# A change to a kernel

A Trainium2 kernel in Tile. Each change is traced through the code before it is run; then its result is given, and at the end why.

## The inputs

From the reference program:

~~~python
D_MODEL = 1024
BATCH = 1
SEQ = 256
DEPTH = 1
CHUNK = 64
Q_BLOCK = 128
HG_HEADS = 8
HG_DK = 128
HG_DV = D_MODEL // HG_HEADS
HG_KW = HG_HEADS * HG_DK
HG_VW = HG_HEADS * HG_DV
FOX_HEADS = 8
FOX_DH = 128
FOX_W = FOX_HEADS * FOX_DH
MEM_LEN = 256
MEM_HEADS = 4
MEM_DH = D_MODEL // MEM_HEADS
D_FF = 2816
N_BRANCH = 2
EPS = 1e-6
IN_SPLITS = [HG_KW, HG_KW, HG_VW, HG_VW, FOX_W, FOX_W, FOX_W, FOX_HEADS, N_BRANCH * D_MODEL]
IN_COLS = sum(IN_SPLITS)
IN_OFFSETS = list(np.cumsum(IN_SPLITS)[:-1])
kernel_name = "hgrn2_fox_macaron_sandwich_hybrid"
_drawn_inputs = setup_inputs
def setup_inputs(seed: int = 0) -> dict:
    key = jax.random.key(seed)
    ks = iter(jax.random.split(key, 40))
    f32 = jnp.float32
    def w(shape, fan_in):
        return jax.random.normal(next(ks), shape, f32) * (fan_in ** -0.5)
    def gain(shape):
        return 1.0 + 0.05 * jax.random.normal(next(ks), shape, f32)
    L, D = DEPTH, D_MODEL
    return {
        "x": jax.random.normal(next(ks), (BATCH, SEQ, D), f32),
        "mem": jax.random.normal(next(ks), (BATCH, MEM_LEN, D), f32),
        "ffn1_pre_g": gain((L, D)),
        "ffn1_w_in": w((L, D, 2 * D_FF), D),
        "ffn1_w_down": w((L, D_FF, D), D_FF),
        "ffn1_post_g": gain((L, D)),
        "mix_pre_g": gain((L, D)),
        "w_in": w((L, D, IN_COLS), D),
        "hg_lb_logits": 0.5 * jax.random.normal(next(ks), (L + 1, HG_HEADS, HG_DK), f32),
        "hg_norm_g": gain((L, HG_VW)),
        "fox_f_bias": 1.0 + 0.5 * jax.random.normal(next(ks), (L, FOX_HEADS), f32),
        "w_branch_a": w((L, HG_VW, D), HG_VW),
        "w_branch_b": w((L, FOX_W, D), FOX_W),
        "b_gate": 0.02 * jax.random.normal(next(ks), (L, N_BRANCH * D), f32),
        "w_out": w((L, D, D), D),
        "mix_post_g": gain((L, D)),
        "mem_pre_g": gain((L, D)),
        "mem_kv_g": gain((L, D)),
        "w_mq": w((L, D, D), D),
        "w_mkv": w((L, D, 2 * D), D),
        "w_mo": w((L, D, D), D),
        "mem_post_g": gain((L, D)),
        "ffn2_pre_g": gain((L, D)),
        "ffn2_w_in": w((L, D, 2 * D_FF), D),
        "ffn2_w_down": w((L, D_FF, D), D_FF),
        "ffn2_post_g": gain((L, D)),
    }
def setup_inputs(seed=0):
    import zlib
    import numpy as np
    out = dict(_drawn_inputs(seed))
    spreads = {}
    factors = {'b_gate': 8.0, 'ffn2_pre_g': 2.951, 'ffn2_post_g': 4.199}
    for name, (base, spread) in spreads.items():
        noise = np.random.default_rng([zlib.crc32(name.encode()), seed]).standard_normal(out[name].shape)
        drawn = base * np.exp(spread * noise) if base else spread * noise
        out[name] = __import__('jax').numpy.asarray(drawn.astype(out[name].dtype))
    for name, factor in factors.items():
        out[name] = (out[name] * factor).astype(out[name].dtype)
    return out
~~~

## The kernel

This version passes the check below. Parts that the changes do not touch are left out, as marked.

~~~python
import math
from contextlib import ExitStack, contextmanager
import concourse.bass as bass
import concourse.tile as tile
from concourse import mybir
from concourse.masks import make_identity
from concourse._compat import with_exitstack
F32 = mybir.dt.float32
F32R = mybir.dt.float32r
I32 = mybir.dt.int32
AF = mybir.ActivationFunctionType
ALU = mybir.AluOpType
AX = mybir.AxisListType
P = 128
D = 1024
T = 256
KB = D // P
D_FF = 2816
FC = 256
GF = 344
NFF = D_FF // FC
EPS = 1e-6
SC_RSTD = 0.375
BIG = 1e30
LEVELS = (0, 1, 2, 4, 8, 16, 32)
STAG = 3
L_ACT = 21
L_F1 = 24
L_IA = 36
L_WO = 28
L_MK = 108
L_MO = 21
L_F2 = 44
L_OA = 20
F_T = (8, 26)
F_O = (27, 42)
L_Y = 16
M_O = (24, 36)
R_AT = (18, 52, 86, 120, 160, 206, 252, 298, 344)
WARM = 8
X_AT = 11
QUADS_1 = (4, 6, 9)
QUADS_2 = (3, 5, 7, 9)
SUMS_AT = (
# ... lines 45 to 47 left out
TO_GATES = 4
L_LAST = 12
_ORDER = [
# ... lines 51 to 56 left out
_AT = {}
# ... lines 58 to 61 left out
N_UNITS = _n
@with_exitstack
def block_kernel(ctx: ExitStack, tc: tile.TileContext, wts, head_in, gf_in, x_in, mem_in, memT_in, cols, rows, fbias, masks, out):
    nc = tc.nc
    V, S, G, PE = nc.vector, nc.scalar, nc.gpsimd, nc.tensor
    cp = ctx.enter_context(tc.tile_pool(name="consts", bufs=1))
    wp = ctx.enter_context(tc.tile_pool(name="weights", bufs=4))
    mp = ctx.enter_context(tc.tile_pool(name="data", bufs=20))
    sp = ctx.enter_context(tc.tile_pool(name="small", bufs=8))
    dp = ctx.enter_context(tc.tile_pool(name="dram", bufs=1, space=bass.MemoryType.DRAM))
    pp = ctx.enter_context(tc.tile_pool(name="psum", bufs=2, space=bass.MemoryType.PSUM))
    log = []
    def MM(*args, **kw):
        log.append(PE.matmul(*args, **kw).ins)
    @contextmanager
    def after(i):
        with tc.high_priority(), tc.issue_after(log[min(i, len(log) - 1)]):
            yield
    count = [0]
    def nm(s):
        count[0] += 1
        return f"{s}_{count[0]}"
    def m4(shape, dt=F32, n="m"):
        return mp.tile(shape, dt, tag="m4", name=nm(n))
    def s1(n=1, dt=F32, name="s"):
        return sp.tile([P, n], dt, tag=f"s{n}", name=nm(name), bufs=16)
    def acc():
        return pp.tile([P, 512], F32, tag="acc", name=nm("acc"), bufs=4)
    def mm():
        return pp.tile([P, 512], F32, tag="mm", name=nm("mm"), bufs=2)
    def trp():
        return pp.tile([P, 512], F32, tag="tr", name=nm("tr"), bufs=2)
    cache = {}
    loads = []
    def parts_of():
        return [wp.tile([P, D], F32R, tag=t, name=nm(t), bufs=8) for t in ("hi", "lo")]
    def load_split(src, n=512):
        raw = wp.tile([P, D], F32, tag="raw", name=nm("raw"), bufs=5)
        hi, lo = parts_of()
        r, h, l = raw, hi, lo
        if n < 512:
            r, h, l = (p.rearrange("p (k n) -> p k n", k=2)[:, :, :n] for p in (raw, hi, lo))
        loads.append(nc.sync.dma_start(r, src).ins)
        S.copy(h, r)
        V.tensor_tensor(out=l, in0=r, in1=h.bitcast(F32), op=ALU.subtract)
        return hi, lo
    def unit(name, i):
        u = _AT[name] + i
        if u not in cache:
            cache[u] = load_split(wts[u - 4])
        return cache[u]
    def chunk(name, c):
        return [unit(name, 4 * c + i) for i in range(4)]
    def blk(units, kb, n=512):
        hi, lo = units[kb // 2]
        o = (kb % 2) * 512
        return hi[:, o : o + n], lo[:, o : o + n]
    def split(hi, lo, src):
        S.copy(hi, src)
        V.tensor_tensor(out=lo, in0=src, in1=hi.bitcast(F32), op=ALU.subtract)
    class Pair:
        def __init__(self, n=2):
            self.h, self.l = [], []
            for _ in range(n):
                self.more()
        def more(self):
            self.h.append(m4([P, 4, T], F32R, "hT"))
            self.l.append(m4([P, 4, T], F32R, "lT"))
        def hi(self, kb, a=0, b=T):
            return self.h[kb // 4][:, kb % 4, a:b]
        def lo(self, kb, a=0, b=T):
            return self.l[kb // 4][:, kb % 4, a:b]
    def proj_tok(ps, X, units, h, n=512):
        a, b = h * P, h * P + P
        for kb in range(KB):
            wh, wl = blk(units, kb, n)
            MM(ps, X.hi(kb, a, b), wh, start=(kb == 0), stop=False)
            MM(ps, X.hi(kb, a, b), wl, start=False, stop=False)
            MM(ps, X.lo(kb, a, b), wh, start=False, stop=(kb == KB - 1))
    def proj_col(ps, X, units, cb):
        a, b = cb * P, cb * P + P
        for kb in range(KB):
            wh, wl = blk(units, kb)
            MM(ps, wh[:, a:b], X.hi(kb), start=(kb == 0), stop=False)
            MM(ps, wh[:, a:b], X.lo(kb), start=False, stop=False)
            MM(ps, wl[:, a:b], X.hi(kb), start=False, stop=(kb == KB - 1))
    def proj_col2(X, units, cbs):
        ps = mm()
        for j, cb in enumerate(cbs):
            proj_col(ps[:, j * T : (j + 1) * T], X, units, cb)
        return ps.rearrange("p (c t) -> p c t", c=2)
    def bc(a, shape, dim):
        return a.unsqueeze(dim).to_broadcast(shape)
    ones = cp.tile([P, P], F32, name="ones")
    V.memset(ones, 1.0)
    ident = cp.tile([P, P], F32, name="ident")
    make_identity(nc, ident)
    warm = s1(name="warm")
    xs = cp.tile([P, 2, D], F32, name="xs")
    cols_s = cp.tile([P, 64], F32, name="cols_s")
    fb_s = cp.tile([8, 1], F32, name="fb_s")
    masks_s = cp.tile([P, len(LEVELS), 64], I32, name="masks_s")
    junk = cp.tile([P, 512], F32, name="junk")
    G_F1, G_MIX, G_MEM, G_KV, G_F2, G_HG, C_LB = 0, 8, 16, 24, 32, 40, 48
    def rstd_of(s, scaled=True):
        v = s1(name="v")
        V.tensor_scalar(out=v, in0=s[:, 0:1], scalar1=s[:, 1:2], scalar2=D * EPS, op0=ALU.add, op1=ALU.add)
        y = s1(name="y")
        V.tensor_scalar(out=y.bitcast(I32), in0=v.bitcast(I32), scalar1=-0.5, scalar2=1597463007.0, op0=ALU.mult, op1=ALU.add)
        t = s1(name="t")
        V.scalar_tensor_tensor(out=t, in0=v, scalar=y, in1=y, op0=ALU.mult, op1=ALU.mult)
        z = s1(name="y")
        V.scalar_tensor_tensor(out=z, in0=t, scalar=3.0, in1=y, op0=ALU.subtract, op1=ALU.mult)
        t = s1(name="t")
        V.scalar_tensor_tensor(out=t, in0=v, scalar=z, in1=z, op0=ALU.mult, op1=ALU.mult)
        w = s1(name="t")
        V.scalar_tensor_tensor(out=w, in0=t, scalar=40.0 / 3.0, in1=t, op0=ALU.subtract, op1=ALU.mult)
        y = s1(name="y")
        V.scalar_tensor_tensor(out=y, in0=w, scalar=80.0, in1=z, op0=ALU.add, op1=ALU.mult)
# ... lines 181 to 183 left out
        V.tensor_scalar(out=r, in0=y, scalar1=-SC_RSTD, scalar2=None, op0=ALU.mult)
        return r
    def rstd_pair(s):
        v, y, z, t, r = (sp.tile([P, 2], F32, tag="s2", name=nm(n), bufs=16) for n in "vyztr")
        V.scalar_tensor_tensor(out=v, in0=s[0], scalar=D * EPS, in1=s[1], op0=ALU.add, op1=ALU.add)
        V.tensor_scalar(out=y.bitcast(I32), in0=v.bitcast(I32), scalar1=-0.5, scalar2=1597463007.0, op0=ALU.mult, op1=ALU.add)
        V.tensor_tensor(out=t, in0=v, in1=y, op=ALU.mult)
        V.tensor_tensor(out=t, in0=t, in1=y, op=ALU.mult)
        V.scalar_tensor_tensor(out=z, in0=t, scalar=3.0, in1=y, op0=ALU.subtract, op1=ALU.mult)
        V.tensor_tensor(out=t, in0=v, in1=z, op=ALU.mult)
        V.tensor_tensor(out=t, in0=t, in1=z, op=ALU.mult)
        V.scalar_tensor_tensor(out=t, in0=t, scalar=40.0 / 3.0, in1=t, op0=ALU.subtract, op1=ALU.mult)
        V.scalar_tensor_tensor(out=t, in0=t, scalar=80.0, in1=z, op0=ALU.add, op1=ALU.mult)
        V.tensor_scalar(out=r, in0=t, scalar1=-SC_RSTD, scalar2=None, op0=ALU.mult)
        return [r[:, 0:1], r[:, 1:2]]
    def ssq(dst, src):
        S.activation(junk[:, : src.shape[-1]], src, AF.Square, accum_out=dst)
    def rstd_x(src):
        s = s1(2, name="ss2")
        for j in range(2):
            ssq(s[:, j : j + 1], src[j])
        return rstd_of(s)
    def x_halves(h):
        return [xs[:, h, 0:512], xs[:, h, 512:]]
    def row_of(r2):
        ps = trp()
        for h in range(2):
            dg = sp.tile([P, P], F32, tag="diag", name=nm("diag"), bufs=2)
            V.tensor_scalar(out=dg, in0=ident, scalar1=r2[h], scalar2=None, op0=ALU.mult)
            MM(ps[:, h * P : (h + 1) * P], ones, dg, start=True, stop=True)
        row = sp.tile([P, T], F32, tag="row", name=nm("row"), bufs=2)
        S.copy(row, ps[:, :T])
        return row
    def gain_split(X, kb, src, g, a=0, b=T, first=False):
        gs = cols_s[:, g + kb : g + kb + 1] if isinstance(g, int) else g
        if first:
            V.tensor_scalar(out=X.hi(kb, a, b), in0=src, scalar1=gs, scalar2=None, op0=ALU.mult)
        else:
            S.activation(X.hi(kb, a, b), src, AF.Copy, scale=gs)
        V.scalar_tensor_tensor(out=X.lo(kb, a, b), in0=src, scalar=gs, in1=X.hi(kb, a, b).bitcast(F32), op0=ALU.mult, op1=ALU.subtract)
# ... lines 224 to 230 left out
        def form(o, x, y, op):
            for q in range(2):
                V.tensor_tensor(out=o[:, 2 * q : 2 * q + 2], in0=x(q), in1=y(q), op=op)
        def of(t):
            return lambda q: t[:, 2 * q : 2 * q + 2]
        def block(h, j):
            return lambda q: full[q][:, :, h * P : h * P + P].rearrange("p (k e) t -> p k e t", e=2)[:, :, j]
# ... lines 238 to 247 left out
    def to_T(X, src, h, g, qs=(0, 1)):
        for q in qs:
            ps = trp()
            for j in range(4):
                kb = 4 * q + j
                PE.transpose(ps[:, j * P : (j + 1) * P], src(kb), ident)
            for j in range(4):
                gain_split(X, 4 * q + j, ps[:, j * P : (j + 1) * P], g, h * P, h * P + P)
    def x_blocks(h):
        return lambda kb: xs[:, h, kb * P : (kb + 1) * P]
    def score_psum():
        return [p[:, a * T : (a + 1) * T] for p in (acc(), acc()) for a in range(2)]
    def load_row(i):
        r = m4([P, D], n="grow")
        nc.sync.dma_start(r, rows[i].partition_broadcast(P))
        return r
    def post(ps, h, grow, factor=1.0, store=False):
        s = s1(2, name="ss2")
        ts = []
        for j in range(2):
            ssq(s[:, j : j + 1], ps[j])
            t = sp.tile([P, 512], F32, tag="z2", name=nm("post"), bufs=3)
# ... lines 270 to 276 left out
    def post_last(ps, h, grow, factor):
        s = s1(2, name="ss2")
        ts = []
        for j in range(2):
            ssq(s[:, j : j + 1], ps[j])
            if j == 0:
                sums = s1(name="v")
                V.tensor_scalar(out=sums, in0=s[:, 0:1], scalar1=D * EPS, scalar2=None, op0=ALU.add)
            else:
                y = s1(name="y")
                S.activation(y, s[:, 1:2], AF.Sqrt, bias=sums)
                v = s1(name="v")
                V.tensor_tensor(out=v, in0=s[:, 1:2], in1=sums, op=ALU.add)
            t = sp.tile([P, 512], F32, tag="z2", name=nm("post"), bufs=3)
# ... lines 291 to 295 left out
        V.scalar_tensor_tensor(out=t, in0=v, scalar=z, in1=z, op0=ALU.mult, op1=ALU.mult)
        r = s1(name="y")
        V.scalar_tensor_tensor(out=r, in0=t, scalar=3.0, in1=z, op0=ALU.subtract, op1=ALU.mult)
# ... lines 299 to 302 left out
    def ffn(w_in, w_dn, X, full, r2, n_tok, i_row, quads, sums, first_half, second_half=None):
# ... lines 304 to 306 left out
        def flush(n):
            if late:
                c = late.pop(0)
                tr = trp()
                trv = tr.rearrange("p (j t) -> p j t", j=2)
                with after(n):
                    for h in range(2):
                        for j in range(2):
                            PE.transpose(trv[:, j, h * P : (h + 1) * P], ats[c, h][:, j * P : (j + 1) * P], ident)
                    split(acts[c][:, 0], acts[c][:, 1], trv)
        mix = []
        def flush_half(c, h, n):
            trv = trp().rearrange("p (j t) -> p j t", j=2)[:, :, :P]
            hs = slice(h * P, h * P + P)
            with after(n):
                for j in range(2):
                    PE.transpose(trv[:, j], ats[c, h][:, j * P : (j + 1) * P], ident)
                split(acts[c][:, 0, :, hs], acts[c][:, 1, :, hs], trv)
        def act_evac(ps, c, h):
            sg = sp.tile([P, FC], F32, tag="c1", name=nm("sg"), bufs=7)
            silu = S.activation(sg, ps[:, :FC], AF.Silu, scale=r2[h])
            if len(ats) == 2 * NFF - 1 and not first_half:
                with tc.issue_after(silu.ins):
                    S.activation(warm, ones[:, 0:1], AF.Sqrt)
            a = sp.tile([P, FC], F32, tag="c1", name=nm("at"), bufs=7)
            V.scalar_tensor_tensor(out=a, in0=ps[:, FC:], scalar=r2[h], in1=sg, op0=ALU.mult, op1=ALU.mult)
            ats[c, h] = a
            if (c, 1 - h) in ats:
                late.append(c)
        def quad(c, n_down):
# ... lines 337 to 339 left out
            def two(src):
                hi, lo = (p.rearrange("p (i n) -> p i n", i=2) for p in parts_of())
                split(hi, lo, src)
                return [(hi[:, i], lo[:, i]) for i in range(2)]
            B11, B21 = [], []
            if sums:
# ... lines 346 to 349 left out
                def sum_of(k):
                    W = wp.tile([P, 2, D], F32, tag="wide", name=nm("wide"), bufs=2)
                    for q in range(2):
                        with tc.issue_after(loads[-1]):
                            loads.append(nc.sync.dma_start(W[:, q], sums[c][(0, 3, 2, 1)[k], q]).ins)
                    return two(W[:, 0].rearrange("p (i n) -> p i n", i=2)) + two(W[:, 1].rearrange("p (i n) -> p i n", i=2))
                def lower():
                    out = []
                    for q in range(2):
                        u = _AT[w_in] + 4 * c + 2 * q
                        raw = wp.tile([P, D], F32, tag="raw", name=nm("raw"), bufs=5).rearrange("p (i n) -> p i n", i=2)
                        loads.append(nc.sync.dma_start(raw, wts[u : u + 2, :, 512:].rearrange("i p n -> p i n")).ins)
                        out += two(raw)
                    return out
                summed = None
            else:
                wide, made = [], [[], [], []]
                def second():
                    V.tensor_tensor(out=t2, in0=t1, in1=W[:, :, 1], op=ALU.add)
                def fourth():
                    for i in range(2):
                        V.tensor_tensor(out=t4[:, i], in0=t2[:, i], in1=raws[i][:, 512:], op=ALU.add)
                for q in range(2):
                    W = wp.tile([P, 2, 2, 512], F32, tag="wide", name=nm("wide"), bufs=2)
                    raws = []
                    for i in range(2):
                        u = _AT[w_in] + 4 * c + 2 * q + i
                        raw = wp.tile([P, D], F32, tag="raw", name=nm("raw"), bufs=5)
# ... lines 378 to 393 left out
                def sum_of(k):
                    if k != 2:
                        t = made[min(k, 2)]
                        return two(t[0]) + two(t[1])
                    with tc.issue_after(first[0]):
                        for W in wide:
                            V.tensor_tensor(out=W[:, :, 0], in0=W[:, :, 0], in1=W[:, :, 1], op=ALU.add)
                        fourth()
                    return two(wide[0][:, :, 0]) + two(wide[1][:, :, 0])
                def lower():
                    return two(wide[0][:, :, 1]) + two(wide[1][:, :, 1])
            T1 = sum_of(0)
            first = []
            def block(h, j):
                hs = slice(h * P, h * P + P)
                return lambda i: (X.hi(2 * i + j)[:, hs], X.lo(2 * i + j)[:, hs])
            def F(h, l):
                return lambda i: (h[:, i], l[:, i])
            def prod(ps, A, B, i, start, stop=False):
                (ah, al), (bh, bl) = A(i), B[i]
                MM(ps, ah, bh, start=start and i == 0, stop=False, skip_group_check=True)
                MM(ps, ah, bl, start=False, stop=False, skip_group_check=True)
                MM(ps, al, bh, start=False, stop=i == 3, skip_group_check=True)
            def prods(ps, A, B, start, stop=False):
                for i in range(4):
                    prod(ps, A, B, i, start, stop)
            def keep(ps):
                t = sp.tile([P, 512], F32, tag="z2", name=nm("keep"), bufs=3)
                S.copy(t, ps)
                return t
            last = c == NFF - 2
            b1, b2, b3 = mm(), mm(), trp()
            n = len(log)
            for i in range(4):
                prod(b1, block(0, 0), B11, i, True)
                prod(b3, block(0, 1), B21, i, True, True)
            if len(late) == 2:
                flush(n + 4)
                flush(n + L_ACT)
            elif sums:
                flush(n + L_ACT)
            else:
                with tc.issue_after(summed):
                    flush(n + L_ACT)
            p1 = keep(b1)
            prods(b2, F(s1h, s1l), T1, True)
            first.append(V.tensor_tensor(out=p1, in0=p1, in1=b3, op=ALU.add).ins)
            act_evac(p1, c, 0)
# ... lines 442 to 457 left out
            def fourth_product():
                prods(b1, block(1, 1), sum_of(3), False, True)
                act_evac(b1, c, 1)
            def third_product():
                prods(b2, F(s4h, s4l), lower(), False, True)
                V.tensor_tensor(out=w, in0=b2, in1=w, op=ALU.subtract)
                act_evac(w, c + 1, 0)
# ... lines 465 to 473 left out
        def act_tok(c, h):
            ps = mm()
            proj_tok(ps, X, chunk(w_in, c), h)
            act_evac(ps, c, h)
        def act_first(c, bank):
            u = chunk(w_in, c)
            outs = [bank(), bank()]
            for kb in range(KB):
                wh, wl = blk(u, kb)
                for i in range(3):
                    for h in range(2):
                        a, b = h * P, h * P + P
                        x, w = ((X.hi(kb, a, b), wh), (X.lo(kb, a, b), wh), (X.hi(kb, a, b), wl))[i]
                        MM(outs[h], x, w, start=(kb == 0 and i == 0), stop=(kb == KB - 1 and i == 2))
            return outs
        def down(c, h, cols=((0, 512), (512, 1024))):
            act = acts[c]
            hs = slice(h * P, (h + 1) * P)
            for j in range(2):
                wh, wl = unit(w_dn, 2 * c + j)
                ah, al = act[:, 0, j, hs], act[:, 1, j, hs]
                for lo, up in cols:
                    for i, (a, w) in enumerate(((ah, wh), (ah, wl), (al, wh))):
                        MM(accs[h][lo // 512][:, lo % 512 : lo % 512 + up - lo], a, w[:, lo:up], start=(c == 0 and j == 0 and i == 0), stop=(c == (NFF - 2 if h and quads and quads[-1] == NFF - 2 else NFF - 1) and j == 1 and i == 2))
        for c in range(n_tok):
            acts[c] = m4([P, 2, 2, T], F32R, "act")
# ... lines 500 to 515 left out
        for c in range(n_tok, NFF):
# ... lines 517 to 525 left out
            if c == 2 and first_half:
                n = len(log)
                outs = act_first(c, mm)
                for h in range(2):
                    flush(n + L_ACT + 24 * h)
                    act_evac(outs[h], c, h)
            else:
                for h in range(2):
                    n = len(log)
                    act_tok(c, h)
                    if c == 2 or c > NFF - STAG + 1 or c - 2 in quads:
                        flush(n + (L_LAST if h and c - 2 in quads else L_ACT))
            if c == NFF - 1:
                flush(n + L_ACT)
# ... lines 540 to 543 left out
            if grow is None and (sums or c > quads[0] + 1):
                grow = load_row(i_row)
                if first_half:
                    with tc.issue_after(loads[-1]):
                        nc.sync.dma_start(masks_s, masks)
            if accs is None:
                accs = [[acc(), acc()], [acc(), acc()]]
# ... lines 551 to 559 left out
        if done == NFF - 2:
# ... lines 561 to 563 left out
            flush_half(NFF - 2, 1, m + L_Y)
        else:
            for cut in (left, right):
                for c in range(done, NFF):
# ... lines 568 to 570 left out
        m = len(log)
        ends = (NFF - 1, NFF - 2) if done == NFF - 2 else range(done, NFF)
        if first_half:
            for c in (NFF - 3, *ends) if done == NFF - 2 else ends:
                down(c, 1)
            first_half(m)
            post(accs[1], 1, grow, 0.5)
        else:
            for cut in (left, right):
                for c in ends:
# ... lines 581 to 583 left out
    heads = [wp.tile([P, D], F32, tag="raw", name=nm("head"), bufs=5) for kb in range(4)]
    for _ in range(2):
        wide = wp.tile([P, 2, D], F32, tag="wide", name=nm("head"), bufs=2)
# ... lines 587 to 591 left out
    for _ in range(WARM):
        MM(wps[:, :P], ones, ones, start=True, stop=True)
    lo_last = warm_last
    for kb in range(KB):
# ... lines 596 to 598 left out
        w = heads[kb][:, T : T + 512]
        with tc.issue_after(lo_last):
            S.copy(hi, w)
        gain_split(X1, kb, heads[kb][:, :T], heads[kb][:, T + 512 + kb : T + 512 + kb + 1], first=kb == 0)
        lo_last = V.tensor_tensor(out=lo, in0=w, in1=hi.bitcast(F32), op=ALU.subtract).ins
    full1 = [m4([P, 4, T], n="full") for _ in range(2)]
    V.tensor_tensor(out=full1[0], in0=X1.h[0].bitcast(F32), in1=X1.l[0].bitcast(F32), op=ALU.add)
    for kb in range(4, KB):
        with tc.issue_after(lo_last):
            S.activation(full1[kb // 4][:, kb % 4], heads[kb][:, :T], AF.Copy, scale=heads[kb][:, T + 512 + kb : T + 512 + kb + 1])
    def norm_1():
        with tc.issue_after(loads[X_AT]):
            for h in range(2):
                nc.sync.dma_start(xs[:, h], x_in[:, h])
        with tc.issue_after(loads[-1]):
            nc.sync.dma_start(cols_s, cols)
            nc.sync.dma_start(fb_s, fbias)
        s = [s1(2, name="ss2") for _ in range(2)]
        for h in range(2):
            for j in range(2):
                ssq(s[j][:, h : h + 1], x_halves(h)[j])
        return rstd_pair(s)
    X2 = Pair(0)
    r2 = [None, None]
    def half(X, r, h, g, *ms):
        for i, m in enumerate(ms):
            with after(m):
                to_T(X, x_blocks(h), h, g, (i,) if len(ms) == 2 else (0, 1))
        r[h] = rstd_x(x_halves(h))
    def first(m):
        X2.more()
        X2.more()
        half(X2, r2, 0, G_MIX, m + L_F1)
    ffn("f1_in", "f1_dn", X1, full1, norm_1, 0, 0, QUADS_1, None, first)
    sums = {c: dp.tile([4, 2, P, D], F32, name=f"sums_{c}") for c in QUADS_2}
    steps = [(c, q, i) for c in QUADS_2 for q in range(2) for i in range(2)]
    slots = []
    brows = []
    def load_step():
        if len(slots) < len(steps) and (brows or len(slots) < TO_GATES):
            c, q, i = steps[len(slots)]
            W = wp.tile([P, 2, 2, 512], F32, tag="wide", name=nm("wide"), bufs=2)
            for e in range(2):
                part, src = W[:, e].rearrange("p j n -> p (j n)"), wts[_AT["f2_in"] + 4 * (c + e - 1) + 2 * q + i]
                if len(slots) < 2:
                    with tc.issue_after(loads[-1]):
                        nc.sync.dma_start(part, src)
                else:
                    G.dma_start(part, src)
            slots.append(W)
    def at(name, c=0):
        if (name, c) not in SUMS_AT:
            return
        k = SUMS_AT.index((name, c))
        (u, q, i), W = steps[k], slots[k]
        last = next(x for x in reversed(nc.cur_bb.bb.instructions) if x.engine == mybir.EngineType.DVE)
        t1, t4, t3, t2 = (W[:, a, b] for a in range(2) for b in range(2))
        with tc.issue_after(last):
            V.tensor_tensor(out=t1, in0=t1, in1=t3, op=ALU.add)
            V.tensor_tensor(out=t3, in0=t3, in1=t2, op=ALU.add)
            V.tensor_tensor(out=t2, in0=t1, in1=t2, op=ALU.add)
            V.tensor_tensor(out=t4, in0=t2, in1=t4, op=ALU.add)
        for e in range(2):
            G.dma_start(sums[u][2 * e : 2 * e + 2, q, :, i * 512 : i * 512 + 512].rearrange("k p n -> p k n"), W[:, e])
        load_step()
    iv = [m4([P, 2, 512], n="iv") for _ in range(2)]
    for h in range(2):
        m = len(log)
        for c in range(2):
            ps = mm()
            proj_tok(ps, X2, chunk("i_a", c), h)
            iv_last = S.activation(iv[c][:, h, :], ps, AF.Copy, scale=r2[h]).ins
        if h == 0:
            half(X2, r2, 1, G_MIX, m + L_IA)
            for _ in range(2):
                load_step()
        at("i_a", h)
    row2 = row_of(r2)
    lbv = cp.tile([P, 8], F32, name="lbv")
    olb = cp.tile([P, 8], F32, name="olb")
    l2 = cols_s[:, C_LB : C_LB + 16].rearrange("p (i h) -> p i h", i=2)
    lmx = s1(8, name="lmx")
    V.tensor_tensor(out=lmx, in0=l2[:, 0], in1=l2[:, 1], op=ALU.max)
    le = s1(16, name="le")
    V.tensor_tensor(out=le.rearrange("p (i h) -> p i h", i=2), in0=l2, in1=bc(lmx, [P, 2, 8], 1), op=ALU.subtract)
    with tc.issue_after(iv_last):
        S.activation(le, le, AF.Exp)
    lsum = s1(8, name="lsum")
    V.tensor_tensor(out=lsum, in0=le[:, 0:8], in1=le[:, 8:16], op=ALU.add)
    V.reciprocal(lsum, lsum)
    V.tensor_tensor(out=lbv, in0=le[:, 0:8], in1=lsum, op=ALU.mult)
    V.tensor_scalar(out=olb, in0=lbv, scalar1=-1.0, scalar2=1.0, op0=ALU.mult, op1=ALU.add)
    fT, kT_, qT_ = [], [], []
    for c in range(2):
        u = chunk("f_a", c)
        f, k = m4([P, 4, T], n="f"), m4([P, 4, T], n="k")
        for j in range(2):
            js = slice(2 * j, 2 * j + 2)
            ps = proj_col2(X2, u, (2 * j, 2 * j + 1))
            f_last = V.tensor_tensor(out=f[:, js], in0=ps, in1=bc(row2, [P, 2, T], 1), op=ALU.mult).ins
            f_sig = S.activation(f[:, js], f[:, js], AF.Sigmoid).ins
            for i in (2 * j, 2 * j + 1):
                hd = 4 * c + i
                V.tensor_scalar(out=f[:, i], in0=f[:, i], scalar1=olb[:, hd : hd + 1], scalar2=lbv[:, hd : hd + 1], op0=ALU.mult, op1=ALU.add)
            at("f_a", 2 * c + j)
        V.tensor_scalar(out=k, in0=f, scalar1=-1.0, scalar2=1.0, op0=ALU.mult, op1=ALU.add)
        fT.append(f)
        kT_.append(k)
    for c in range(2):
        u = chunk("q_a", c)
        q = m4([P, 4, T], n="q")
        for j in range(2):
            js = slice(2 * j, 2 * j + 2)
            ps = proj_col2(X2, u, (2 * j, 2 * j + 1))
            V.tensor_tensor(out=q[:, js], in0=ps, in1=bc(row2, [P, 2, T], 1), op=ALU.mult)
            with tc.issue_after(f_sig):
                S.activation(q[:, js], q[:, js], AF.Silu)
        qT_.append(q)
    masks32 = cp.tile([P, len(LEVELS) - 1, 32], I32, name="masks32")
    with tc.issue_after(f_last):
        V.tensor_tensor(out=masks32, in0=masks_s[:, : len(LEVELS) - 1, 0:32], in1=masks_s[:, : len(LEVELS) - 1, 32:64], op=ALU.bitwise_or)
    def odd(a, m):
        return a.rearrange("p (n i m) -> p n i m", i=2, m=m)[:, :, 1] if m else a
    def odd_even(g, m):
        Qv = qT_[g].rearrange("p h t -> p (h t)").rearrange("p (a i m) -> p a i m", i=2, m=m)[:, :, 1]
        Kv = kT_[g].rearrange("p h t -> p (h t)").rearrange("p (a i m) -> p a i m", i=2, m=m)[:, :, 0]
        return Qv, Kv
    class Rec:
        def __init__(self, g):
            self.g, self.f = g, fT[g]
            self.aux = m4([P, D], n="aux")
            self.ATd = self.aux[:, 256:512]
            self.T = [self.aux[:, 512:], sp.tile([P, T], F32, tag="tq", name=nm("tq"), bufs=2)]
            G.memset(self.ATd, 0.0)
            self.AT = self.f.rearrange("p h t -> p (h t)").rearrange("p (h b t) -> p h b t", h=4, b=2)
            self.cur = self.f.rearrange("p h t -> p (h t)")
            self.li = 0
        def products(self, m):
            K, Q = kT_[self.g], qT_[self.g]
            self.ps = acc()
            if m < 32:
                w = 16 if m else 32
                for i in range(4):
                    for b in range(2):
                        for k in range(4):
                            t0, o = 128 * b + 32 * k, (i * 2 + b) * w
                            MM(self.ps[32 * k : 32 * k + 32, o : o + w], K[:, i, t0 : t0 + 32], odd(Q[:, i, t0 : t0 + 32], m), start=True, stop=True, tile_position=(0, 32 * k))
            elif m == 32:
                for i in range(4):
                    for b in range(2):
                        for c in range(2):
                            t0, o = 128 * b + 64 * c, (i * 2 + b) * 32
                            MM(self.ps[64 * c : 64 * c + 32, o : o + 32], K[:, i, t0 : t0 + 32], Q[:, i, t0 + 32 : t0 + 64], start=True, stop=True, tile_position=(0, 64 * c))
            elif m == 64:
                for i in range(4):
                    for b in range(2):
                        t0 = 128 * b
                        MM(self.ps[64 * b : 64 * b + 64, i * 64 : i * 64 + 64], K[:, i, t0 : t0 + 64], Q[:, i, t0 + 64 : t0 + 128], start=True, stop=True)
            else:
                for i in range(4):
                    MM(self.ps[:, i * P : (i + 1) * P], K[:, i, 0:128], Q[:, i, 128:256], start=True, stop=True)
        def grow(self, m):
            K, Q = kT_[self.g], qT_[self.g]
            if m == 0:
                V.tensor_tensor(out=Q, in0=Q, in1=self.f, op=ALU.mult)
                return
            n = D // (2 * m)
            Tv = self.cur[:, : 2 * n].rearrange("p (a i) -> p a i", i=2)
            Qv, Kv = odd_even(self.g, m)
            V.tensor_tensor(out=Qv, in0=Qv, in1=bc(Tv[:, :, 0], [P, n, m], 2), op=ALU.mult)
            V.tensor_tensor(out=Kv, in0=Kv, in1=bc(Tv[:, :, 1], [P, n, m], 2), op=ALU.mult)
            if m < 64:
                nxt = self.T[self.li % 2]
                self.li += 1
                V.tensor_tensor(out=nxt[:, :n], in0=Tv[:, :, 0], in1=Tv[:, :, 1], op=ALU.mult)
                self.cur = nxt
            if m == 1:
                G.memset(self.AT[64:128, :, :, 0:64], 0.0)
                G.memset(self.AT[32:64, :, :, 0:32], 0.0)
                G.memset(self.AT[96:128, :, :, 64:96], 0.0)
        def keep(self, m, li):
            ps, AT = self.ps, self.AT
            if m == 0:
                V.copy_predicated(self.ATd.rearrange("p (a t) -> p a t", t=32), bc(masks32[:, li], [P, 8, 32], 1), ps[:, :256].rearrange("p (a t) -> p a t", t=32))
            elif m < 32:
                V.copy_predicated(odd(self.ATd, m), bc(odd(masks32[:, li], m), [P, 8, 16 // m, m], 1), ps[:, :128].rearrange("p (n m) -> p n m", m=m))
            elif m == 32:
                for k in range(4):
                    S.copy(AT[32 * k : 32 * k + 32, :, :, 32 * k : 32 * k + 32], self.ATd[32 * k : 32 * k + 32].rearrange("p (h b t) -> p h b t", h=4, b=2))
                for c in range(2):
                    S.copy(AT[64 * c : 64 * c + 32, :, :, 64 * c + 32 : 64 * c + 64], ps[64 * c : 64 * c + 32, :256].rearrange("p (h b t) -> p h b t", h=4, b=2))
            elif m == 64:
                for b in range(2):
                    S.copy(AT[0:64, :, b, 64:128], ps[64 * b : 64 * b + 64, :256].rearrange("p (h t) -> p h t", h=4))
            else:
                self.A128 = self.aux[:, 512:].rearrange("p (h t) -> p h t", h=4)
                S.copy(self.A128, ps.rearrange("p (h t) -> p h t", h=4))
    recs = [Rec(0), Rec(1)]
    r0 = len(log)
    Gt = [m4([P, D], n="G") for _ in range(2)]
    zf = [s1(8, name="zf") for _ in range(2)]
    for c in range(3):
        u = [load_split(gf_in[4 * c + i], GF) for i in range(4)]
        n = min(GF, D - c * GF)
        for h in range(2):
            ps = mm()
            proj_tok(ps[:, :GF], X2, u, h, GF)
            sig_last = S.activation(Gt[h][:, c * GF : c * GF + n], ps[:, :n], AF.Silu, scale=r2[h]).ins
            if n < GF:
                V.tensor_scalar(out=zf[h], in0=ps[:, n:GF], scalar1=r2[h], scalar2=None, op0=ALU.mult)
    fz = sp.tile([8, T], F32, tag="fz", name="fz", bufs=1)
    fa = sp.tile([8, T], F32, tag="fa", name="fa", bufs=1)
    cc = sp.tile([8, T], F32, tag="fz", name="cc", bufs=1)
    cd = dp.tile([8, T], F32, name="cd")
    def forget(m):
        pf = trp()
        with after(m):
            for h in range(2):
                PE.transpose(pf[0:8, h * P : (h + 1) * P], zf[h], ident)
        V.tensor_scalar(out=fz, in0=pf[0:8, :T], scalar1=fb_s, scalar2=None, op0=ALU.add)
        V.scalar_tensor_tensor(out=fa, in0=fz, scalar=-1.0, in1=fz, op0=ALU.mult, op1=ALU.max)
        with tc.issue_after(sig_last):
            S.activation(fa, fa, AF.Exp, scale=-1.0)
        S.activation(fa, fa, AF.Ln, bias=1.0)
        V.scalar_tensor_tensor(out=fa, in0=fz, scalar=0.0, in1=fa, op0=ALU.min, op1=ALU.subtract)
        V.tensor_tensor_scan(out=cc, data0=ones[0:8, 0:1].to_broadcast([8, T]), data1=fa, initial=0.0, op0=ALU.mult, op1=ALU.add)
        G.dma_start(cd, cc)
    kb_, qb_, vb_ = [], [], []
    for c in range(2):
        for name, lst, sc in (("k_b", kb_, 1.0), ("q_b", qb_, 1.0 / math.sqrt(128.0))):
            u = chunk(name, c)
            t = m4([P, 4, T], n=name)
            m = len(log)
            for j in range(2):
                ps = proj_col2(X2, u, (2 * j, 2 * j + 1))
                for i in range(2):
                    V.scalar_tensor_tensor(out=t[:, 2 * j + i], in0=ps[:, i], scalar=sc, in1=row2, op0=ALU.mult, op1=ALU.mult)
            lst.append(t)
            if c == 0 and name == "k_b":
                forget(m + 30)
    for li, m in enumerate(LEVELS + (64, 128)):
        with after(r0 + R_AT[li]):
            for r in recs:
                r.products(m)
            for r in recs:
                if m < 128:
                    r.grow(m)
            for r in recs:
                r.keep(m, li)
    ATs, A128s = [r.AT for r in recs], [r.A128 for r in recs]
    OA = Pair()
    for h in range(2):
        ps = [acc(), acc()]
        for hd in range(8):
            g, i = hd // 4, hd % 4
            isl = slice(i * P, (i + 1) * P)
            o = ps[g][:, isl]
            MM(o, ATs[g][:, i, h, :], iv[g][:, h, isl], start=True, stop=(h == 0))
            if h == 1:
                MM(o, A128s[g][:, i, :], iv[g][:, 0, isl], start=False, stop=True)
        r = rstd_x(ps)
        for j in range(2):
            V.scalar_tensor_tensor(out=Gt[h][:, j * 512 : (j + 1) * 512], in0=ps[j], scalar=r, in1=Gt[h][:, j * 512 : (j + 1) * 512], op0=ALU.mult, op1=ALU.mult)
    cbc = m4([P, 8, P], n="cbc")
    G.dma_start(cbc, cd[:, 0:P].partition_broadcast(P))
    cbm = []
    for g in range(2):
        t = m4([P, 4, T], n="cbm")
        G.dma_start(t, cd[4 * g : 4 * g + 4, :].partition_broadcast(P))
        tv = t.rearrange("p h (b s) -> p (h b) s", b=2)
        G.affine_select(out=tv, in_=tv, pattern=[[0, 8], [-1, P]], compare_op=ALU.is_ge, fill=BIG, base=0, channel_multiplier=1)
        cbm.append(t)
    ct = s1(16, name="ct")
    pc = trp()
    for h in range(2):
        PE.transpose(pc[:, h * 8 : h * 8 + 8], cc[:, h * P : (h + 1) * P], ident[0:8, 0:8])
    V.tensor_copy(ct, pc[:, :16])
    ps_, pT0s, pT1s = {}, [], []
    def fox_scores(g):
        k, q = kb_[g], qb_[g]
        for h in range(2):
            ns = P * (h + 1)
            if h == 0:
                pv = trp().rearrange("p (i s) -> p i s", i=4)
                pv = [pv[:, i] for i in range(4)]
                p = sp.tile([P, 4, P], F32, tag="z2", name=nm("p0"), bufs=3)
            else:
                pv = score_psum()
                p = m4([P, 4, T], n="p1")
            mx, sm = s1(4, name="mx"), s1(4, name="sm")
            for i in range(4):
                MM(pv[i], q[:, i, h * P : (h + 1) * P], k[:, i, :ns], start=True, stop=True)
            for i in range(4):
                hd = 4 * g + i
                c1 = ct[:, h * 8 + hd : h * 8 + hd + 1]
                if h == 1:
                    V.scalar_tensor_tensor(out=p[:, i, 0:P], in0=pv[i][:, 0:P], scalar=c1, in1=cbc[:, hd], op0=ALU.add, op1=ALU.subtract)
                ds_ = slice(h * P, (h + 1) * P)
                V.scalar_tensor_tensor(out=p[:, i, ds_], in0=pv[i][:, ds_], scalar=c1, in1=cbm[g][:, i, ds_], op0=ALU.add, op1=ALU.subtract)
            V.tensor_reduce(out=mx, in_=p, axis=AX.X, op=ALU.max, negate=True)
            for i in range(4):
                S.activation(p[:, i], p[:, i], AF.Exp, bias=mx[:, i : i + 1], accum_out=sm[:, i : i + 1])
            V.reciprocal(sm, sm)
            V.tensor_tensor(out=p, in0=p, in1=bc(sm, [P, 4, ns], 2), op=ALU.mult)
            ps_[g, h] = p
    def fox_pT(g):
        pT0 = m4([P, 4, T], n="pT0")
        pT1 = sp.tile([P, 4, P], F32, tag="pT1", name=nm("pT1"), bufs=1)
        for h in range(2):
            for b in range(h + 1):
# ... lines 909 to 912 left out
                if b == 0:
                    S.copy(pT0[:, :, h * P : (h + 1) * P], trv)
                else:
                    V.tensor_copy(pT1, trv)
        pT0s.append(pT0)
        pT1s.append(pT1)
    OB = Pair(0)
    def fox_out(g):
        v, pT0, pT1 = vb_[g], pT0s[g], pT1s[g]
        OB.more()
        for j in range(2):
            po = acc()
            for a in range(2):
                i = 2 * j + a
                isl = slice(i * P, (i + 1) * P)
                MM(po[:, a * T : (a + 1) * T], v[:, 0, isl], pT0[:, i], start=True, stop=False)
                MM(po[:, a * T + P : (a + 1) * T], v[:, 1, isl], pT1[:, i], start=False, stop=True)
            i2 = slice(2 * j, 2 * j + 2)
            split(OB.h[g][:, i2], OB.l[g][:, i2], po.rearrange("p (a t) -> p a t", a=2))
    fox_scores(0)
# ... lines 933 to 941 left out
    for h in range(2):
        with after(len(log) - L_OA * (2 - h)):
            to_T(OA, lambda kb: Gt[h][:, kb * P : (kb + 1) * P], h, G_HG)
    zs = []
    def gates(c):
        u = chunk("gates", c)
        z = m4([P, 2, 512], n="zg")
        if c == 0:
            brows.append(wp.tile([P, 4, 512], F32, tag="wide", name=nm("brow"), bufs=2))
        brow = brows[0][:, c]
        with tc.issue_after(loads[-1]):
            nc.sync.dma_start(brow, rows[4 + c // 2, c % 2 * 512 : c % 2 * 512 + 512].partition_broadcast(P))
        for h in range(2):
# ... lines 955 to 962 left out
    for g in range(2):
        with after(m + F_T[g]):
            fox_pT(g)
        with after(m + F_O[g]):
            fox_out(g)
    memT_s = [m4([P, 4, T], n="memT") for _ in range(2)]
    for j in range(2):
        nc.sync.dma_start(memT_s[j], memT_in[:, 4 * j : 4 * j + 4, :])
    M = Pair()
# ... lines 972 to 984 left out
    Y = Pair()
    def y_T(c, h, m):
        tr = trp()
        with after(m):
            for i in range(4):
                PE.transpose(tr[:, i * P : (i + 1) * P], zs[c][:, h, i * P : (i + 1) * P], ident)
            hs = slice(h * P, (h + 1) * P)
            split(Y.h[c][:, :, hs], Y.l[c][:, :, hs], tr.rearrange("p (i t) -> p i t", i=4))
    for c in range(2):
# ... lines 994 to 1009 left out
    def rows_proj(ps, X, name, h, kbs, cols=(0, 1)):
        a, b = h * P, h * P + P
        for kb in kbs:
            wh, wl = unit(name, kb)
            for n in cols:
                ns = slice(n * 512, (n + 1) * 512)
                for i, (xx, w) in enumerate(((X.hi(kb, a, b), wh), (X.hi(kb, a, b), wl), (X.lo(kb, a, b), wh))):
                    MM(ps[n], xx, w[:, ns], start=(kb == 0 and i == 0), stop=(kb == KB - 1 and i == 2))
    X3 = Pair()
    r3 = [None, None]
# ... lines 1020 to 1031 left out
    KM, QM, VM = Pair(0), Pair(0), Pair(0)
    m = len(log)
    for c in range(2):
        u = chunk("mk", c)
        KM.more()
        for j in range(2):
            js = slice(2 * j, 2 * j + 2)
            ps = proj_col2(M, u, (2 * j, 2 * j + 1))
            t = sp.tile([P, 2, T], F32, tag="z2", name=nm("km"), bufs=3)
            V.tensor_tensor(out=t, in0=ps, in1=bc(rowm, [P, 2, T], 1), op=ALU.mult)
            split(KM.h[c][:, js], KM.l[c][:, js], t)
            at("mk", 2 * c + j)
            if j == 0:
                half(X3, r3, c, G_MEM, m + (L_WO, L_MK)[c], m + (L_WO, L_MK)[c] + 16)
    for c in range(2):
        u = chunk("mq", c)
        QM.more()
        for j in range(2):
            js = slice(2 * j, 2 * j + 2)
            ps = proj_col2(X3, u, (2 * j, 2 * j + 1))
            split(QM.h[c][:, js], QM.l[c][:, js], ps)
        at("mq", c)
    def mem_v(c):
        u = chunk("mv", c)
        VM.more()
        for h in range(2):
            ps = mm()
            proj_tok(ps, M, u, h)
            vh = VM.h[c].rearrange("p a t -> p (a t)")[:, h * 512 : (h + 1) * 512]
            vl = VM.l[c].rearrange("p a t -> p (a t)")[:, h * 512 : (h + 1) * 512]
            S.activation(vh, ps, AF.Copy, scale=rm[h])
            V.scalar_tensor_tensor(out=vl, in0=ps, scalar=rm[h], in1=vh.bitcast(F32), op0=ALU.mult, op1=ALU.subtract)
    mem_v(0)
    pT = Pair()
    for h in range(2):
        a, b = h * P, (h + 1) * P
        sc = s1(name="sc")
        V.tensor_scalar(out=sc, in0=r3[h], scalar1=1.0 / 16.0, scalar2=None, op0=ALU.mult)
        pv = score_psum()
        for i in range(4):
            for j in range(2):
                kb = 2 * i + j
                MM(pv[i], QM.hi(kb, a, b), KM.hi(kb), start=(j == 0), stop=False)
                MM(pv[i], QM.hi(kb, a, b), KM.lo(kb), start=False, stop=False)
                MM(pv[i], QM.lo(kb, a, b), KM.hi(kb), start=False, stop=(j == 1))
        mx, sm = s1(4, name="mx"), s1(4, name="sm")
        for i in range(4):
            V.tensor_reduce(out=mx[:, i : i + 1], in_=pv[i], axis=AX.X, op=ALU.max, negate=True)
        V.tensor_scalar(out=mx, in0=mx, scalar1=sc, scalar2=None, op0=ALU.mult)
        p = m4([P, 4, T], n="pm")
        for i in range(4):
            S.activation(p[:, i], pv[i], AF.Exp, bias=mx[:, i : i + 1], scale=sc, accum_out=sm[:, i : i + 1])
        V.reciprocal(sm, sm)
        V.tensor_tensor(out=p, in0=p, in1=bc(sm, [P, 4, T], 2), op=ALU.mult)
        for sb in range(2):
            tr = trp()
# ... lines 1088 to 1091 left out
    AO = Pair()
    def mem_out(i):
        ps = trp()
        for j in range(2):
            o = ps[:, j * T : (j + 1) * T]
            for sb in range(2):
                n = sb * 512 + (2 * (i % 2) + j) * P
                vh = VM.h[i // 2][:, n // T, n % T : n % T + P]
                vl = VM.l[i // 2][:, n // T, n % T : n % T + P]
                MM(o, vh, pT.h[sb][:, i], start=(sb == 0), stop=False)
                MM(o, vl, pT.h[sb][:, i], start=False, stop=False)
                MM(o, vh, pT.l[sb][:, i], start=False, stop=(sb == 1))
        i2 = slice(2 * (i % 2), 2 * (i % 2) + 2)
        split(AO.h[i // 2][:, i2], AO.l[i // 2][:, i2], ps.rearrange("p (a t) -> p a t", a=2))
    m = len(log)
    mem_v(1)
    at("mv", 1)
    for i in range(2):
        with after(m + M_O[i]):
            mem_out(i)
    for i in range(2, 4):
# ... lines 1113 to 1127 left out
    def second(m):
        half(X4, r4, 1, G_F2, m + L_F2)
    ffn("f2_in", "f2_dn", X4, None, r4, 2, 3, QUADS_2, sums, None, second)
def _layout(inputs):
# ... lines 1132 to 1134 left out
    def by_cols(w):
        n = w.shape[1] // 512
        return w.reshape(4, 2, P, n, 512).transpose(3, 0, 2, 1, 4).reshape(n * 4, P, D)
    def ff_cols(w):
        w = w.reshape(4, 2, P, 2, NFF, FC).transpose(4, 0, 2, 1, 3, 5)
        return w.reshape(NFF * 4, P, D)
    def by_rows(w):
        return w.reshape(-1, P, D)
# ... lines 1143 to 1159 left out
    def nat(x):
        return x[0].reshape(2, P, D).transpose(1, 0, 2)
    def tra(x):
        return x[0].T.reshape(KB, P, T).transpose(1, 0, 2)
    def col(v):
        return v.reshape(-1, P).T
# ... lines 1166 to 1173 left out
    masks = np.stack(
        [((s == t) if m == 0 else ((s // m) % 2 == 0) & (t // m == s // m + 1)).astype(np.int32) for m in LEVELS], axis=1
    )
    xT = tra(a["x"])
# ... lines 1178 to 1186 left out
def kernel(**inputs):
# ... lines 1188 to 1191 left out
    for name, a in _layout(inputs).items():
        arrays[f"in_{name}_dram"] = a
        args.append(nc.dram_tensor(f"in_{name}_dram", a.shape, mybir.dt.from_np(a.dtype), kind="ExternalInput").ap())
    args.append(nc.dram_tensor("out_0_dram", (T, D), F32, kind="ExternalOutput").ap())
    with tile.TileContext(nc) as tc:
        block_kernel(tc, *args)
    r = _run(nc, [arrays], core_ids=[0])
    return r.results[0]["out_0_dram"].reshape(1, T, D)
~~~

## The check

Each version is built for the chip and then run in the instruction-level simulator with its race detector on. The run must end, and the outputs must be finite and agree with the reference within bounds. A version can fail by a data race, a semaphore race, a deadlock, NaN or inf, wrong values, a read of memory that it has not written, or a refusal by the build. The simulator fills memory that was never written with NaN and refuses most reads of bytes that still belong to an earlier tile. Tile gives a tile its slot at its first write; tiles of one tag take their slots in the order in which the code first writes them, while other ready work may be reordered; a deadlock over slots is found when the kernel is built. The race detector takes semaphore waits and drains, with what follows from them, as order. Queue order serves between TensorE's matmuls and transposes, except in the row-tile case below; on another engine it does not order a compute instruction's write after an earlier compute instruction's read, whatever the distance. It also counts as data races, when nothing orders them, two engines on one PSUM bank and 32-partition quadrant, reads included; two matmuls from different row tiles of one tiling mode into one bank and quadrant; and two Pool instructions in which different Q7 cores both read or both write the same 16 partitions, the cores being counted from each operand's start partition. A wait on an engine's compute instruction covers its earlier compute instructions. Most reads of SBUF or PSUM bytes last written under another tensor's name are refused, padding included.

## Change 1, to the kernel above

~~~diff
--- before.py
+++ after.py
@@ -714,9 +714,6 @@
             with tc.issue_after(f_sig):
                 S.activation(q[:, js], q[:, js], AF.Silu)
         qT_.append(q)
-    masks32 = cp.tile([P, len(LEVELS) - 1, 32], I32, name="masks32")
-    with tc.issue_after(f_last):
-        V.tensor_tensor(out=masks32, in0=masks_s[:, : len(LEVELS) - 1, 0:32], in1=masks_s[:, : len(LEVELS) - 1, 32:64], op=ALU.bitwise_or)
     def odd(a, m):
         return a.rearrange("p (n i m) -> p n i m", i=2, m=m)[:, :, 1] if m else a
     def odd_even(g, m):
@@ -727,7 +724,7 @@
         def __init__(self, g):
             self.g, self.f = g, fT[g]
             self.aux = m4([P, D], n="aux")
-            self.ATd = self.aux[:, 256:512]
+            self.ATd = self.aux[:, :512]
             self.T = [self.aux[:, 512:], sp.tile([P, T], F32, tag="tq", name=nm("tq"), bufs=2)]
             G.memset(self.ATd, 0.0)
             self.AT = self.f.rearrange("p h t -> p (h t)").rearrange("p (h b t) -> p h b t", h=4, b=2)
@@ -736,13 +733,18 @@
         def products(self, m):
             K, Q = kT_[self.g], qT_[self.g]
             self.ps = acc()
-            if m < 32:
-                w = 16 if m else 32
+            if m == 0:
                 for i in range(4):
                     for b in range(2):
                         for k in range(4):
-                            t0, o = 128 * b + 32 * k, (i * 2 + b) * w
-                            MM(self.ps[32 * k : 32 * k + 32, o : o + w], K[:, i, t0 : t0 + 32], odd(Q[:, i, t0 : t0 + 32], m), start=True, stop=True, tile_position=(0, 32 * k))
+                            t0, o = 128 * b + 32 * k, (i * 2 + b) * 64 + 32 * (k % 2)
+                            MM(self.ps[32 * k : 32 * k + 32, o : o + 32], K[:, i, t0 : t0 + 32], Q[:, i, t0 : t0 + 32], start=True, stop=True, tile_position=(0, 32 * k))
+            elif m < 32:
+                for i in range(4):
+                    for b in range(2):
+                        for c in range(2):
+                            t0, o = 128 * b + 64 * c, (i * 2 + b) * 32
+                            MM(self.ps[64 * c : 64 * c + 64, o : o + 32], K[:, i, t0 : t0 + 64], odd(Q[:, i, t0 : t0 + 64], m), start=True, stop=True, tile_position=(0, 64 * c))
             elif m == 32:
                 for i in range(4):
                     for b in range(2):
@@ -774,17 +776,15 @@
                 self.cur = nxt
             if m == 1:
                 G.memset(self.AT[64:128, :, :, 0:64], 0.0)
-                G.memset(self.AT[32:64, :, :, 0:32], 0.0)
-                G.memset(self.AT[96:128, :, :, 64:96], 0.0)
         def keep(self, m, li):
             ps, AT = self.ps, self.AT
             if m == 0:
-                V.copy_predicated(self.ATd.rearrange("p (a t) -> p a t", t=32), bc(masks32[:, li], [P, 8, 32], 1), ps[:, :256].rearrange("p (a t) -> p a t", t=32))
+                V.copy_predicated(self.ATd.rearrange("p (a t) -> p a t", t=64), bc(masks_s[:, li], [P, 8, 64], 1), ps.rearrange("p (a t) -> p a t", t=64))
             elif m < 32:
-                V.copy_predicated(odd(self.ATd, m), bc(odd(masks32[:, li], m), [P, 8, 16 // m, m], 1), ps[:, :128].rearrange("p (n m) -> p n m", m=m))
+                V.copy_predicated(odd(self.ATd, m), bc(odd(masks_s[:, li], m), [P, 8, 32 // m, m], 1), ps[:, :256].rearrange("p (n m) -> p n m", m=m))
             elif m == 32:
-                for k in range(4):
-                    S.copy(AT[32 * k : 32 * k + 32, :, :, 32 * k : 32 * k + 32], self.ATd[32 * k : 32 * k + 32].rearrange("p (h b t) -> p h b t", h=4, b=2))
+                for c in range(2):
+                    S.copy(AT[64 * c : 64 * c + 64, :, :, 64 * c : 64 * c + 64], self.ATd[64 * c : 64 * c + 64].rearrange("p (h b t) -> p h b t", h=4, b=2))
                 for c in range(2):
                     S.copy(AT[64 * c : 64 * c + 32, :, :, 64 * c + 32 : 64 * c + 64], ps[64 * c : 64 * c + 32, :256].rearrange("p (h b t) -> p h b t", h=4, b=2))
             elif m == 64:
~~~

### Trace

1. The hunks, in order.
- Hunk 1 removes `masks32` (a `cp` tile, [P, 6, 32] I32) and the VectorE `bitwise_or` that built it from `masks_s`.
- Hunk 2 widens `ATd` from `aux[:, 256:512]` to `aux[:, :512]` (tag `m4`). The `G.memset(self.ATd, 0.0)` grows with it.
- Hunk 3 splits `products`. For m == 0 it keeps 32×32 matmuls at column `o = (i*2+b)*64 + 32*(k%2)` of an `acc` bank. For m = 1..16 it uses 64-partition outputs, 32 columns wide, at `tile_position=(0, 64*c)`.
- Hunk 4a removes two GpSimd memsets, on `AT[32:64, :, :, 0:32]` and `AT[96:128, :, :, 64:96]`.
- Hunk 4b makes `keep` read `masks_s` directly, read all 512 columns of `ps` at m == 0 and `ps[:, :256]` at m < 32, and copy two 64×64 blocks from `ATd` into `AT` at m == 32.

2. Hunk 1. The removed instruction waited on the DMA into `masks_s` and was queued after `f_last`. The new readers of `masks_s` are the `copy_predicated` calls. Tile orders them after `nc.sync.dma_start(masks_s, masks)` in the first `ffn`, as a read after a write. No other printed line uses `masks32`. This hunk leaves nothing unordered.

3. Hunk 2. `aux` is [P, 1024] fp32. `ATd` now takes columns 0..511, and `T[0]` and `A128` take `aux[:, 512:]`, so the ranges are disjoint. The memset covers all 128 partitions × 512 columns of SBUF, so every byte of `ATd` is written under the name `aux` before `keep` touches it. The tile size is unchanged.

4. Hunk 3, m == 0, by hand. Each matmul has stationary `K[:, i, t0:t0+32]` (128×32) and moving `Q[:, i, t0:t0+32]`.
- i=0, b=0: k=0 writes partitions 0..31, columns 0..31. k=1 writes partitions 32..63, columns 32..63. k=2 writes 64..95, columns 0..31. k=3 writes 96..127, columns 32..63.
- i=1, b=1 (base 192): k=0 and k=2 write columns 192..223; k=1 and k=3 write 224..255.
- i=3, b=1 (base 448): k=0 and k=2 write 448..479; k=1 and k=3 write 480..511, the last column of the bank.

In each of the eight 64-column groups, quadrants 0 and 2 get only the lower 32 columns, and quadrants 1 and 3 only the upper 32. That is 32 matmuls × 32 × 32 = 32768 elements out of 128 × 512 = 65536, so half of the tile is left unwritten. All the matmuls use row position 0, so no conflict across row tiles arises.

5. Hunk 4b, m == 0. The read is `V.copy_predicated(self.ATd.rearrange(..., t=64), bc(masks_s[:, li], [P, 8, 64], 1), ps.rearrange("p (a t) -> p a t", t=64))`. The data operand's access pattern is the whole `ps`, 128 partitions × 512 columns.

Does anything write partitions 0..31, columns 32..63 of this tile first? `self.ps = acc()` is a fresh tile. Its only writers are the matmuls of step 4, and there is no memset. The Trainium skill, "PSUM — Partial Sum Buffer", states that a first matmul clears only the written-bits over its bank and quadrants, and that bytes it does not write keep their old data. So `start=True` does not fill the gaps.

Tag `acc` has four slots. The first `ffn` used all four as `accs`, and `down` wrote their full 512 columns on all partitions. The gap bytes were therefore last written under an earlier `acc_N` name. The check refuses most reads of such bytes, padding included.

The mask does select only the diagonal (`s == t` for m == 0), which lies inside written blocks if s is the partition modulo 64; the definitions of s and t are left out of `_layout`. That would protect the values in `ATd`, but the source operand still names the gap bytes. The Trainium skill does not say how a predicate affects the read. In the passing version the read was `ps[:, :256]` with w = 32 and every k writing the same columns, so all 128 × 256 elements read were covered. The new read is of bytes that still hold another tile's data, and it occurs at li = 0 for `recs[0]`.

6. Hunk 3, m = 1..16. Stationary `K[:, i, t0:t0+64]` is 128×64, and `odd(Q[..., t0:t0+64], m)` has 32 elements: [32, 1] for m=1, [2, 16] for m=16.
- First trip: partitions 0..63, columns 0..31; c=1 gives partitions 64..127, same columns.
- Last trip: o = 7×32 = 224, columns 224..255.

The output's start partition equals the column position, 0 or 64, as the Trainium skill, "TensorE: Matmul & The Clock Gate", requires. `ps[:, :256]` is fully written on all partitions, and that is exactly the range that `keep` reads.

7. Shapes in `keep`, m < 32. For m=4, `odd(ATd, 4)` is [P, 64, 4], the mask is [P, 8, 8, 4], and `ps[:, :256]` is [P, 64, 4]: 256 elements each. For m=16 the shapes are [P, 16, 16], [P, 8, 2, 16] and [P, 16, 16]. Group a = i*2+b lines up: 32 odd positions per 64 columns of `ATd` against 32 columns of `ps`. There is one PSUM tensor input, and the SBUF mask starts at partition 0. At m == 0 the shapes are [P, 8, 64] for all three operands. The counts and operands are consistent.

8. Hunk 4a against the m == 32 copies. `AT` is [P, 4, 2, 128] over `f`.
- c=0 copies `ATd[0:64]` ([64, 4, 2, 64]) into rows 0..63, columns 0..63. This includes rows 32..63 × columns 0..31.
- c=1 fills rows 64..127 × columns 64..127, which includes rows 96..127 × columns 64..95.

Those lower blocks come from the zeroed `ATd`, and the masks admit only t ≥ s, so the removed memsets are replaced by zeros. The following `S.copy` from `ps` overwrites rows 64c..64c+31 × columns 64c+32..64c+63. It is a write after a write on one tile, which Tile tracks. Rows 64..127 × columns 0..63 keep their memset, and rows 0..63 × columns 64..127 come from m == 64. With one Pool memset left per `Rec`, the removal takes away waits on the reads of `f`; the ScalarE copies get their own waits on those reads. `AT` ends up fully defined.

9. Weighing. No refusal by the build follows from the printed lines: tile positions, shapes and space all hold (steps 3, 6, 7). No race or deadlock appears. The one fault is that of step 5, where the m == 0 `copy_predicated` names half a bank that this `acc` tile never wrote, on every schedule. The remaining doubt is whether the simulator checks source bytes that the mask leaves unselected; if it does not, the values would come out right. By the stated rule on reads under another tensor's name, the run is expected to stop at the first `keep(0, 0)` with a read of another tile's data.

Verdict before the run: it reads memory that it has not written, or goes out of bounds (chance of passing: 22 in 100).

### Result

The version read memory that it had not written, or went out of bounds.

~~~text
RuntimeError: Attempt to read data for psum tensor acc_631_3323 (id: 70) accessed memory that's potentially conflicting with
  - acc_83_442 (line 89, id: 10)
~~~

## Trying a fix

Step 5 found this fault. The tile read, `acc_631_3323` (id: 70), is an `acc` bank that the m == 0 matmuls half fill, and `acc_83_442` (line 89, id: 10) owns the gaps. The products must cover all that the 64-column masked read names.

~~~diff
--- before.py
+++ after.py
@@ -737,7 +737,7 @@
                 for i in range(4):
                     for b in range(2):
-                        for k in range(4):
-                            t0, o = 128 * b + 32 * k, (i * 2 + b) * 64 + 32 * (k % 2)
-                            MM(self.ps[32 * k : 32 * k + 32, o : o + 32], K[:, i, t0 : t0 + 32], Q[:, i, t0 : t0 + 32], start=True, stop=True, tile_position=(0, 32 * k))
+                        for c in range(2):
+                            t0, o = 128 * b + 64 * c, (i * 2 + b) * 64
+                            MM(self.ps[64 * c : 64 * c + 64, o : o + 64], K[:, i, t0 : t0 + 64], Q[:, i, t0 : t0 + 64], start=True, stop=True, tile_position=(0, 64 * c))
             elif m < 32:
                 for i in range(4):
~~~

Eight groups of 64 columns on both partition halves give 8 × 2 × 64 × 64 = 65536 elements, the whole bank, so no gap remains. The diagonal products stay the same, and the mask drops the new off-diagonal ones. The tile positions are those already used for m = 1 to 16. `log` grows by fewer entries, but the `R_AT` anchors precede these matmuls. What remains is a risk of a hidden fault in left-out mask code or in scheduling, which weighs little. Chance of passing: 88 in 100.

The patched version passed the check.

The run confirms that 64×64 products at m == 0 fill every byte that the masked read names; the patched version was not run on a chip. It cures the fault and keeps the full-bank read, giving up only the 32×32 products at m == 0. That "the mask drops the new off-diagonal ones" rests on the left-out definitions of s and t; the passing outputs bear it out. `keep` is another printed place to mend, not tried here: at m == 0 it could read in each quadrant only the 32 columns that its products wrote.

## Why change 1 failed

The rule comes from the check: most reads of bytes last written under another tensor's name are refused, this one among them. The refusal shows that the simulator takes the bytes read from the operand's access pattern, not from the mask. Before the change the read stopped at column 256 and all four quadrants wrote the same columns, so nothing unwritten was named. If the m == 0 mask selects only written diagonal elements, the stale bytes would likely not reach `ATd`; the failing version was not run on a chip.

The trace in hindsight. Step 5 decided it, with the half-bank count of step 4. One count is off: step 8 speaks of one Pool memset left per `Rec`, but only `AT` is down to one, since `G.memset(self.ATd, 0.0)` also remains; the verdict does not rest on it. The result settles the doubt of step 9: source bytes are checked even where the mask would likely leave them unselected. The patched version keeps the lines of steps 2, 3, 6, 7 and 8, so in the simulator those closures hold. Three points rested on left-out lines: the meaning of s and t in step 5, the zeros below the diagonal in step 8, and full coverage of the banks by `down`, whose last calls are partly left out.

To carry over. When a change alters which bytes are written in a tile or which bytes a read names, compare the written partitions and columns, quadrant by quadrant for matmul outputs, with the source pattern of the read; in this check a mask on `copy_predicated` does not excuse naming bytes that the tile has not written.
